# A change to a kernel

A Trainium2 kernel in raw Bass. Each change is traced through the code before it is run; then its result is given, and at the end why.

## The inputs

From the reference program:

~~~python
D_MODEL = 1024
BATCH = 1
SEQ = 256
DEPTH = 1
DEC_BATCH = 8
DEC_SEQ = 1
PAST_LEN = 2048
PAGE_SIZE = 128
POOL_WIDTH = D_MODEL // 2
POOL_GROUPS = 4
POOL_GROUP_DIM = POOL_WIDTH // POOL_GROUPS
POOL_WINDOWS = (2, 4, 8, 16)
POOL_HIST = max(POOL_WINDOWS) - 1
MLSTM_WIDTH = D_MODEL - POOL_WIDTH
MLSTM_HEADS = 4
HEAD_DIM = MLSTM_WIDTH // MLSTM_HEADS
CHUNK = 128
MIX_WIDTH = POOL_WIDTH + MLSTM_WIDTH
IN_COLS = POOL_WIDTH + 4 * MLSTM_WIDTH + 2 * MLSTM_HEADS
N_EXPERTS = 32
TOP_K = 4
D_FF = D_MODEL
SWIGLU_ALPHA = 1.702
SWIGLU_LIMIT = 7.0
MOE_BLOCK = 128
PLE_DIM = 256
DN_ALPHA = (2 * DEPTH) ** 0.25
DN_BETA = (8 * DEPTH) ** -0.25
LN_EPS = 1e-5
F32 = jnp.float32
kernel_name = 'hybrid_pool_mlstm_moe_deepnorm_step'
_drawn_inputs = setup_inputs
def setup_inputs(seed: int = 0) -> dict:
    key = jax.random.key(seed)
    ks = jax.random.split(key, 27)
    def nrm(k, shape, s):
        return s * jax.random.normal(k, shape, F32)
    H, dh = MLSTM_HEADS, HEAD_DIM
    return {
        'x_prompt': nrm(ks[0], (BATCH, SEQ, D_MODEL), 1.0),
        'x_sample': nrm(ks[1], (DEC_BATCH, DEC_SEQ, D_MODEL), 1.0),
        'state_pool': nrm(ks[2], (DEPTH, DEC_BATCH, POOL_HIST, POOL_WIDTH), 1.0),
        'state_mlstm_C': nrm(ks[3], (DEPTH, DEC_BATCH, H, dh, dh), 0.1),
        'state_mlstm_n': nrm(ks[4], (DEPTH, DEC_BATCH, H, dh), 0.1),
        'state_mlstm_m': nrm(ks[5], (DEPTH, DEC_BATCH, H), 0.5),
        'p_prompt': nrm(ks[6], (DEPTH, BATCH, SEQ, PLE_DIM), 1.0),
        'p_sample': nrm(ks[7], (DEPTH, DEC_BATCH, DEC_SEQ, PLE_DIM), 1.0),
        'w_in': nrm(ks[8], (DEPTH, D_MODEL, IN_COLS), D_MODEL ** -0.5),
        'b_i': nrm(ks[9], (DEPTH, H), 0.1),
        'b_f': jax.random.uniform(ks[10], (DEPTH, H), F32, 3.0, 6.0),
        'w_pool': nrm(ks[11], (DEPTH, POOL_GROUPS, POOL_GROUP_DIM, POOL_GROUP_DIM), POOL_GROUP_DIM ** -0.5),
        'pool_scale': 1.0 + nrm(ks[12], (DEPTH, POOL_WIDTH), 0.1),
        'mh_g': 1.0 + nrm(ks[13], (DEPTH, MLSTM_WIDTH), 0.1),
        'w_out': nrm(ks[14], (DEPTH, MIX_WIDTH, D_MODEL), DN_BETA * MIX_WIDTH ** -0.5),
        'ln1_g': 1.0 + nrm(ks[15], (DEPTH, D_MODEL), 0.1),
        'ln1_b': nrm(ks[16], (DEPTH, D_MODEL), 0.02),
        'w_router': nrm(ks[17], (DEPTH, D_MODEL, N_EXPERTS), D_MODEL ** -0.5),
        'b_router': nrm(ks[18], (DEPTH, N_EXPERTS), 0.01),
        'w_mlp1': nrm(ks[19], (DEPTH, N_EXPERTS, D_MODEL, 2 * D_FF), D_MODEL ** -0.5),
        'b_mlp1': nrm(ks[20], (DEPTH, N_EXPERTS, 2 * D_FF), 0.02),
        'w_mlp2': nrm(ks[21], (DEPTH, N_EXPERTS, D_FF, D_MODEL), DN_BETA * D_FF ** -0.5),
        'b_mlp2': nrm(ks[22], (DEPTH, N_EXPERTS, D_MODEL), 0.02),
        'ln2_g': 1.0 + nrm(ks[23], (DEPTH, D_MODEL), 0.1),
        'ln2_b': nrm(ks[24], (DEPTH, D_MODEL), 0.02),
        'w_ple': nrm(ks[25], (DEPTH, PLE_DIM, D_MODEL), DN_BETA * PLE_DIM ** -0.5),
        'w_ple_gate': nrm(ks[26], (DEPTH, D_MODEL, D_MODEL), D_MODEL ** -0.5),
    }
def setup_inputs(seed=0):
    import zlib
    import numpy as np
    out = dict(_drawn_inputs(seed))
    spreads = {}
    factors = {'b_router': 3.347, 'b_mlp1': 8.0, 'b_mlp2': 6.29, 'ln2_b': 2.974}
    for name, (base, spread) in spreads.items():
        noise = np.random.default_rng([zlib.crc32(name.encode()), seed]).standard_normal(out[name].shape)
        drawn = base * np.exp(spread * noise) if base else spread * noise
        out[name] = __import__('jax').numpy.asarray(drawn.astype(out[name].dtype))
    for name, factor in factors.items():
        out[name] = (out[name] * factor).astype(out[name].dtype)
    return out
~~~

## The kernel

This version passes the check below. Parts that the changes do not touch are left out, as marked.

~~~python
from contextlib import ExitStack
import numpy as np
import concourse.bass as bass
from concourse import mybir
F32 = mybir.dt.float32
BF16 = mybir.dt.bfloat16
I32 = mybir.dt.int32
U32 = mybir.dt.uint32
ALU = mybir.AluOpType
ACT = mybir.ActivationFunctionType
AX = mybir.AxisListType
P = 128
D = 1024
KD = D // P
SEQ = 256
SAMPLES = 8
TOK = SEQ + SAMPLES
# ... lines 18 to 23 left out
EXPERTS = 32
# ... lines 25 to 27 left out
BLOCK = 64
PASSES = -(-TOK // BLOCK)
STEP = 4
TABLE = PASSES * EXPERTS + 2 * STEP
GTABLE = TABLE + 1
FAR = 16384.0
ALPHA = 2.0 ** 0.25
# ... lines 35 to 37 left out
SLOTS = 16
SLOT = 2048
# ... lines 40 to 45 left out
C_ID, C_CAUSAL, C_BEFORE, C_ONES, C_SLOT = 0, 128, 256, 384, 512
# ... lines 47 to 51 left out
C_EPS = C_BLK + PASSES
# ... lines 53 to 79 left out
def build(nc, consts, x_prompt, x_sample, state_pool, state_C, state_n, state_m, p_prompt, p_sample,
# ... lines 81 to 84 left out
    with ExitStack() as ctx:
# ... lines 86 to 88 left out
        def sem(name):
            if name not in sems:
                sems[name] = ctx.enter_context(nc.semaphore(name))
            return sems[name]
        ctx.enter_context(nc.allow_non_contiguous_dma(reason="gate columns and small states"))
        ring = sb("ring", [P, SLOTS, SLOT])
        cst = sb("cst", [P, C_END])
        xreg = sb("xreg", [P, 3 * D])
        lnreg = sb("lnreg", [P, 2 * D])
        proj = sb("proj", [P, TILES, TOK])
# ... lines 99 to 109 left out
        stat = sb("stat", [P, 64])
# ... lines 111 to 113 left out
        ident = cst[:, C_ID:C_ID + P]
        ones = cst[:, C_ONES:C_ONES + P]
        eps = cst[:, C_EPS:C_EPS + 1]
        xtok = xreg[:, :].rearrange("p (c d) -> p c d", c=3)
# ... lines 118 to 121 left out
        vweighted = lnreg[:, 1024:1536].rearrange("p (h d) -> p h d", h=HEADS)
        CT = lnreg[:, 1536:2048].rearrange("p (h d) -> p h d", h=HEADS)
        softp = lnreg[0:HEADS, 0:256]
        logf = lnreg[0:HEADS, 256:512]
        cumf = lnreg[0:HEADS, 512:768]
        runmax = lnreg[0:HEADS, 768:1024]
        rows = lnreg[0:HEADS, 1024:1024 + 7 * P].rearrange("h (q t) -> h q t", q=7)
# ... lines 129 to 154 left out
        s_gate = stat[0:STATES, 0:2]
        s_col = [stat[0:STATES, 2 + i:3 + i] for i in range(14)]
        (S_M0, S_LF, S_INTER, S_M, S_NM, S_DW, S_SC, S_EMT, S_QK, S_NQ, S_DEN, S_R, S_T, S_RSTD) = range(14)
        s_bn = stat[0:STATES, 16:22]
        s_mv = stat[0:STATES, 22:24]
        h_bn = sb("h_bn", [P, HEADS, 6])
        h_mv = stat[:, 30:38].rearrange("p (h m) -> p h m", h=HEADS)
        h_rstd = stat[:, 38:42]
        ln_bn = stat[:, 42:54]
        row_bn = [ln_bn, h_bn[:, 0:2, :].rearrange("p h s -> p (h s)"), h_bn[:, 2:4, :].rearrange("p h s -> p (h s)")]
        row_mv = [stat[:, 30 + 2 * c:32 + 2 * c] for c in range(3)]
        row_rstd = [stat[:, 38 + c:39 + c] for c in range(3)]
        ln2_cols = small[:, 126:142].rearrange("p (s k) -> p s k", s=2)
        ln1_cols = small[:, 142:158].rearrange("p (s k) -> p s k", s=2)
        ln1_shift = [stat[:, 58 + c:59 + c] for c in range(3)]
# ... lines 170 to 180 left out
        def slots(s, n, width):
            return ring[:, s:s + n, :].rearrange("p s f -> p (s f)")[:, 0:width]
# ... lines 183 to 185 left out
        bsrc = ring[0:3 * EXPERTS, 14:16, :].rearrange("p s f -> p (s f)")[:, 0:3 * FF]
        moe = proj[:, :, :].rearrange("p t n -> p (t n)")
        off = [0]
        def part(n):
            off[0] += n
            return moe[:, off[0] - n:off[0]]
# ... lines 192 to 203 left out
        gate_table = part(3 * GTABLE).rearrange("p (c n) -> p c n", c=3)
        assert off[0] <= T_O * TOK
        onehot = part(3 * BLOCK).rearrange("p (c s) -> p c s", c=3)
        places = part(3 * 2 * EXPERTS).rearrange("p (c r e) -> p c r e", c=3, r=2)
        xgT = part(512).rearrange("p (q h s) -> p q h s", q=4, h=2)
        glu_at = off[0]
# ... lines 210 to 212 left out
        act_out = part(512)
        assert off[0] <= TILES * TOK
        sample_row = moe[0:SAMPLES, glu_at:glu_at + D]
# ... lines 216 to 222 stand in the diff
        combine_in = mix_flat[:, 0:512 + 2 * TOK]
        embedded_rows = mix_flat[:, 1088:1088 + D]
        embedded_samples = hist_mix[:, 768:1024]
# ... lines 226 to 235 left out
        total = xT[:, :, :].rearrange("p k n -> p (k n)")[:, 0:2 * D].rearrange("p (c d) -> p c d", c=2)
        x2T = ring[:, 13:15, :].rearrange("p s f -> p (s f)")[:, 0:KD * TOK].rearrange("p (k n) -> p k n", k=KD)
# ... lines 238 to 250 left out
        def pair_place(slot):
            return ring[:, slot:slot + 2, :].rearrange("p s f -> p (s f)")
        def gate_out(c):
            return ring[:, 10 + c, 0:D]
        def final(c, n):
            return total[0:n, c, :] if c < 2 else xtok[0:n, 2, :]
        LAST_BANKS = {0: (bank[7], bank[4]), 1: (bank[2], bank[3]), 2: (bank[5], bank[0])}
        P_BANK = bank[1][:, 0:2 * P]
# ... lines 259 to 267 left out
        before = [2 if s < 4 else 1 if s < 10 else 0 for s in range(SLOTS)]
        @block.sync
        def _(sp):
            for c, (t0, n) in enumerate(CHUNKS):
                src = x_prompt[0, t0:t0 + n, :] if c < 2 else x_sample[:, 0, :]
                sp.dma_start(xtok[0:n, c, :], src).then_inc(sem(f"x_in{c}"), 16)
            def load_block(b):
                col = COLUMNS_IN[b]
                for half in range(2):
                    s = 2 * b + half
                    sp.dma_start(ring[:, s, :].rearrange("p (k n) -> p k n", k=4),
# ... lines 279 to 303 left out
            for i, src in enumerate((ln1_g, ln1_b)):
# ... lines 305 to 307 left out
            def load_w_out(s):
                sp.wait_ge(sem("tile_ps"), 4 * (s // 2) + 4)
                sp.dma_start(ring[:, s, :].rearrange("p (k n) -> p k n", k=2),
# ... lines 311 to 317 left out
            sp.dma_start(qb, q_row.partition_broadcast(P)).then_inc(sem("cq_in"), 16)
# ... lines 319 to 324 left out
            sp.dma_start(kb, k_row.partition_broadcast(P)).then_inc(sem("kb_in"), 16)
# ... lines 326 to 336 left out
            for c in range(2):
                sp.dma_start(xtok[:, c, :], x_prompt[0, c * P:(c + 1) * P, :]).then_inc(sem("x_again"), 16)
            sp.dma_start(xtok[0:SAMPLES, 2, :], x_sample[:, 0, :]).then_inc(sem("x_again"), 16)
# ... lines 340 to 342 left out
            sp.dma_start(early_p[:, 0, :], p_prompt[0, 0, P:2 * P, :]).then_inc(sem("p_in"), 16)
            sp.dma_start(early_p[0:SAMPLES, 1, :], p_sample[0, :, 0, :]).then_inc(sem("p_in"), 16)
            sp.wait_ge(sem("Cnew_done"), 1)
# ... lines 346 to 354 stand in the diff
            sp.wait_ge(sem("C_out"), 16)
            load_next(6)
            sp.wait_ge(sem("mix_ps"), 5)
            for n in range(12, SLOTS, 2):
# ... lines 359 to 370 left out
            npass = sp.value_load(extra[0:1, 0:1], min_val=0, max_val=PASSES - 1) + 1
            with sp.If(npass > 1):
                with sp.Fori(1, npass) as b:
# ... lines 374 to 376 left out
            used = npass * (EXPERTS * UNITS)
# ... lines 378 to 380 left out
            sp.dma_start(ring[:, 5, 0:PLE], p_prompt[0, 0, 0:P, :]).then_inc(sem("p_in"), 16)
            sp.dma_start(ring[:, 4, :].rearrange("p (k n) -> p k n", k=2),
                         w_ple[0].rearrange("(k p) n -> p k n", p=P)).then_inc(sem("ple_in"), 16)
            wait_slot(7)
            for i in range(4):
                if 6 + i == 8:
                    wait_slot(9)
                sp.dma_start(ring[:, 6 + i, :].rearrange("p (k n) -> p k n", k=2),
                             w_ple_gate[0, 256 * i:256 * i + 256, :].rearrange("(k p) n -> p k n", p=P))\
                  .then_inc(sem(f"pgate_in{i}"), 16)
            for i, src in enumerate((ln2_g, ln2_b)):
                sp.dma_start(lnreg[:, D * i:D * i + D], src.partition_broadcast(P).rearrange("p o d -> p (o d)"))\
# ... lines 393 to 405 left out
        def _(pe):
            pe.wait_ge(sem("ident_in"), 16)
            for g in range(6):
# ... lines 409 to 412 left out
                for k in range(4):
                    last = pe.transpose(bank[g][:, k * P:k * P + n],
                                        xtok[0:n, c, (4 * half + k) * P:(4 * half + k + 1) * P], ident[0:n, 0:n])
                last.then_inc(sem("xT_ps"), 1)
            pe.wait_ge(sem("xT_done"), 6)
            def project(t):
# ... lines 419 to 422 left out
                for k in range(KD):
# ... lines 424 to 426 left out
                    w = ring[:, s, :].rearrange("p (k n) -> p k n", k=4)
# ... lines 428 to 430 left out
            def turn_tokens(dst, first_tile, c):
                for h in range(HEADS):
                    last = pe.transpose(dst[:, h * P:(h + 1) * P], proj[:, first_tile + h, c * P:(c + 1) * P], ident)
# ... lines 434 to 442 left out
            def values(c, dst, dden):
                for h in range(HEADS):
                    pe.matmul(dst[:, h * P:(h + 1) * P], decayed[:, c, h, :], vtok[:, c, h, :], start=True, stop=True)
# ... lines 446 to 448 left out
            def memory(c, dst, dn):
# ... lines 450 to 492 left out
            def sample_rows(i):
# ... lines 494 to 498 left out
                pe.transpose(bank[6][0:STATES, i * HD:(i + 1) * HD], scol[:, i, :], ident).then_inc(sem("srow_ps"), 1)
# ... lines 500 to 563 left out
            last.then_inc(sem("cfin_ps"), 1)
# ... lines 565 to 608 left out
            pe.transpose(bank[7][0:STATES, 0:P], scq, ident).then_inc(sem("scq_ps"), 1)
# ... lines 610 to 613 left out
            for h in range(HEADS):
                pe.transpose(bank[4][:, h * P:(h + 1) * P], CT[:, h, :], ident)
            pe.transpose(bank[3][0:HEADS, 0:P], nstate, ident).then_inc(sem("cfin_ps"), 1)
            pe.wait_ge(sem("sample_heads"), 2)
            pe.transpose(bank[7][:, P:P + STATES], srow[:, SY, :], ident[0:STATES, 0:STATES])\
              .then_inc(sem("scq_ps"), 1)
            pe.wait_ge(sem("hT_done"), 2)
            pe.wait_ge(sem("p_in"), 32)
            for i, n in ((0, P), (1, SAMPLES)):
                for k in range(2):
                    last = pe.transpose(bank[6][:, 256 * k + P * i:256 * k + P * i + n],
                                        early_p[0:n, i, k * P:(k + 1) * P], ident[0:n, 0:n])
            last.then_inc(sem("pT_ps"), 1)
            pe.wait_ge(sem("shT_done"), 1)
            pe.wait_ge(sem("cfin_done"), 3)
            for k in range(KD):
                w = ring[:, k // 2, :].rearrange("p (k n) -> p k n", k=2)
# ... lines 631 to 648 left out
            def early_embedding(half, ks):
                for k in ks:
                    last = pe.matmul(EMBED_BANKS[1][half][:, :], early_pT[:, k, 0:P],
                                     early_wple[:, k, 512 * half:512 * half + 512], start=(k == 0), stop=(k == 1))
                if ks[-1] == 1:
                    last.then_inc(sem("ple_ps"), 1)
            pe.wait_ge(sem("ple_in"), 16)
            for k in range(2):
                for q in range(4):
                    last = pe.matmul(EMBED_BANKS[2][0][32 * q:32 * q + SAMPLES, 0:256], early_pT[:, k, P:P + SAMPLES],
                                     early_wple[:, k, 256 * q:256 * q + 256], start=(k == 0), stop=(k == 1))
            last.then_inc(sem("ple_ps"), 1)
# ... lines 661 to 673 left out
            count_places(0, (2, 1))
            count_places(2, (1,))
            logit_rows(2)
# ... lines 677 to 683 stand in the diff
                        last = pe.matmul(bank[2][BLOCK * h:BLOCK * (h + 1), :], onehot[0:m, c, 0:BLOCK],
                                         xtok[0:m, c, 512 * h:512 * h + 512], start=(c == 0), stop=(c == 2))
                last.then_inc(sem("gathered"), 1)
            def turn_places():
                pe.wait_ge(sem("passes_ready"), 1)
                for c, (t0, n) in enumerate(CHUNKS):
                    last = pe.transpose(bank[3][0:2 * EXPERTS, t0:t0 + n],
                                        places[0:n, c].rearrange("p r e -> p (r e)"), ident[0:n, 0:n])
# ... lines 692 to 695 left out
            def combine(c, buffer, banks=(bank[7], bank[4])):
                if c < 2:
                    for h in range(2):
                        half = slice(BLOCK * h, BLOCK * (h + 1))
                        last = pe.matmul(banks[h][:, :], hotT[half, buffer, c * P:(c + 1) * P], eout[half, :],
                                         start=True, stop=True)
                else:
                    for q in range(4):
                        for h in range(2):
                            half = slice(BLOCK * h, BLOCK * (h + 1))
                            last = pe.matmul(banks[h][32 * q:32 * q + SAMPLES, 0:P], hotT[half, buffer, SEQ:TOK],
                                             eout[half, q * P:(q + 1) * P], start=True, stop=True)
                last.then_inc(sem("comb_ps"), 1)
            def turn_gathered():
                for q in range(4):
                    last = pe.transpose(bank[6][:, q * P:(q + 1) * P], xg_of_pairs[:, q // 2, q % 2, :], ident)
                last.then_inc(sem("xgT_ps"), 1)
            def expert(n, j):
                i4 = n - j
                pe.wait_ge(sem("xgT_done"), n + 1)
                pe.wait_ge(sem("h_read"), n * 2 + 1)
                for t in range(2):
                    for q in range(2):
                        col = FF * t + 512 * q
                        pe.matmul(bank[q][BLOCK * t:BLOCK * (t + 1), :], sel[:, j % 2, 0:BLOCK],
                                  bias_parts[:, col:col + 512], start=True, stop=False)
                for k in range(KD):
                    u = UNITS * j + k
# ... lines 724 to 730 stand in the diff
                            col = FF * t + 512 * q
                            last = pe.matmul(bank[q][BLOCK * t:BLOCK * (t + 1), :], xgT[:, k % 4, k // 4, :],
                                             ring[:, s, col:col + 512], start=False, stop=(k == KD - 1))
# ... lines 734 to 747 stand in the diff
                pe.wait_ge(sem("hotT_done"), n + 1)
                spread_places((j + 1) % 2)
                for m in range(4):
                    if m == 0:
                        pe.wait_ge(sem("act_ready"), n * 2 + 2)
                    last = pe.transpose(bank[3][:, m * P:(m + 1) * P], act_out[:, m * P:(m + 1) * P], ident)
# ... lines 754 to 757 left out
                for h in range(2):
                    pe.matmul(bank[4][BLOCK * h:BLOCK * (h + 1), :], sel[:, j % 2, 0:BLOCK],
                              bias_parts[:, 2 * FF + 512 * h:2 * FF + 512 * h + 512], start=True, stop=False)
                pe.wait_ge(sem("aT_done"), n + 1)
                for k in range(8):
# ... lines 763 to 766 left out
                    w = ring[:, s, :].rearrange("p (a f) -> p a f", a=2)
                    t, m = k // 4, k % 4
                    for h in range(2):
                        last = pe.matmul(bank[4][BLOCK * h:BLOCK * (h + 1), :], aT[:, m, BLOCK * t:BLOCK * (t + 1)],
                                         w[:, k % 2, 512 * h:512 * h + 512], start=False, stop=(k == 7))
# ... lines 772 to 790 stand in the diff
            pe.wait_ge(sem("hotT_done"), npass * EXPERTS + 1)
            combine(0, (STEP - 1) % 2, LAST_BANKS[0])
# ... lines 793 to 804 stand in the diff
                return ring[:, 6 + k // 2, :].rearrange("p (k n) -> p k n", k=2)[:, k % 2, :]
            def embedding():
                for half in range(2):
# ... lines 808 to 810 left out
                    last.then_inc(sem("ple_ps"), 1)
            def turn_x2(c, before):
                n = CHUNKS[c][1]
                for half in range(2):
# ... lines 815 to 817 left out
                    for k in range(4):
                        kk = 4 * half + k
                        last = pe.transpose((bank[7], bank[4])[half][:, k * P:k * P + n],
                                            final(c, n)[:, kk * P:(kk + 1) * P], ident[0:n, 0:n])
# ... lines 822 to 842 left out
            pe.wait_ge(sem("ple_done"), 5)
# ... lines 844 to 854 left out
        def _(dve):
            counts = {}
            def step(ins, name="dve_chain"):
                counts[name] = counts.get(name, 0) + 1
                ins.then_inc(sem(name), 1)
                dve.wait_ge(sem(name), counts[name])
            TT = dve.tensor_tensor
            TS = dve.tensor_scalar
            STT = dve.scalar_tensor_tensor
# ... lines 864 to 878 left out
            def more(ins, name="dve_chain"):
                counts[name] = counts.get(name, 0) + 1
                ins.then_inc(sem(name), 1)
            empty_tile(0)
            dve.wait_ge(sem("cst_in"), 16)
            more(dve.tensor_copy(before16, cst[:, C_BEFORE:C_BEFORE + P]))
            more(dve.tensor_copy(ones16, ones))
            more(dve.memset(far_row, FAR))
            more(dve.memset(mask, 0.0))
# ... lines 888 to 895 left out
            step(STT(softp, fgate[:, :], -1.0, fgate[:, :], ALU.mult, ALU.min), "soft_ready")
# ... lines 897 to 992 left out
            dve.engine_nop().then_inc(sem("vtok_done"), 1)
# ... lines 994 to 1036 left out
            step(TT(hout[:, 1], hout[:, 1], bank[5][:, :].rearrange("p (h t) -> p h t", h=HEADS), ALU.add))
            step(TT(den, bank[3][:, 12:16], sc1, ALU.mult))
            step(TT(den, den, bank[3][:, 8:12], ALU.add), "num_done")
# ... lines 1040 to 1042 left out
            step(TT(CT, CT, bank[4][:, :].rearrange("p (h d) -> p h d", h=HEADS), ALU.add))
            step(TT(nstate, nstate, dec_b, ALU.mult))
            step(TT(nstate, nstate, bank[3][:, 16:20], ALU.add), "ct_ready")
            dve.wait_ge(sem("scq_ps"), 1)
            step(TS(srow[:, SCQ, :], bank[7][0:STATES, 0:P], s_col[S_SC], None, ALU.mult))
            step(STT(srow[:, SY, :], srow[:, SV, :], s_col[S_QK], srow[:, SCQ, :], ALU.mult, ALU.add))
            step(STT(s_col[S_T], s_col[S_DEN], -1.0, s_col[S_DEN], ALU.mult, ALU.max))
# ... lines 1050 to 1059 left out
            for h in range(HEADS):
                ins = STT(mixT[:, 4 + h, SEQ:TOK],
# ... lines 1062 to 1064 left out
            def half_stats(c, half, x):
                n = CHUNKS[c][1]
                more(dve.bn_stats(row_bn[c][0:n, 6 * half:6 * half + 6], x))
            def moments(c, name):
                n = CHUNKS[c][1]
                dve.wait_ge(sem("dve_chain"), counts["dve_chain"])
                more(dve.bn_aggr(row_mv[c][0:n, :], row_bn[c][0:n, :]), name)
            def ln1_scale(i, c):
# ... lines 1073 to 1077 left out
                more(STT(row_term[0:n, c, :], row_terms[0:n, 0:EXPERTS], ln1_shift[c][0:n, :],
                         row_terms[0:n, EXPERTS:2 * EXPERTS], ALU.mult, ALU.add))
            def residual(c, half, b):
                x = xtok[:, c, 512 * half:512 * half + 512]
                step(STT(x, x, ALPHA, b[:, :], ALU.mult, ALU.add), "rows_summed")
                half_stats(c, half, x)
            def route(i):
# ... lines 1085 to 1088 left out
                step(STT(logits[0:n, c, :], logits_bank[c][0:n, P:P + EXPERTS], row_rstd[c][0:n, :], row_term[0:n, c, :],
                         ALU.mult, ALU.add))
# ... lines 1091 to 1095 left out
                with nc.allow_low_precision(reason="a sum of zeros and at most one one"):
                    step(dve.tensor_reduce(mask[0:n, c, :], oh4[0:n].rearrange("p k e -> p e k"), AX.X, ALU.add),
                         "mask_ready")
            def peak_of(i):
                c = ORDER[i]
                n = CHUNKS[c][1]
                more(TS(peak[0:n, c:c + 1], top[0:n, c, 0:1], -1.0, None, ALU.mult), "top_ready")
            def gates_of(i):
# ... lines 1104 to 1106 left out
                step(dve.tensor_tensor_reduce(weight[0:n, c, :], weight[0:n, c, :], mask[0:n, c, :], 1.0, 0.0, ALU.mult,
                                              ALU.add, gate_sum[0:n, c, 0:1]))
# ... lines 1109 to 1118 left out
            x = xtok[0:SAMPLES, 2, :]
            step(STT(x, x, ALPHA, mix2, ALU.mult, ALU.add), "rows_summed")
# ... lines 1121 to 1127 left out
            route(1)
            peak_of(0)
            peak_of(1)
# ... lines 1131 to 1137 stand in the diff
            first = pos_table[:, :, 0:EXPERTS]
            step(STT(first, mask, -FAR, bank[3][:, 0:3 * EXPERTS].rearrange("p (c e) -> p c e", c=3), ALU.mult, ALU.add))
            def one_hot(n, parity):
                TT(onehot, cst[:, C_SLOT:C_SLOT + BLOCK].unsqueeze(1).to_broadcast([P, 3, BLOCK]),
                   pos_table[:, :, bass.ds(n, 1)].to_broadcast([P, 3, BLOCK]), ALU.is_equal).then_inc(sem("onehot_ready"), 1)
                dve.tensor_copy(sel[:, parity, :], cst[0:3 * EXPERTS, bass.ds(n + C_SEL, 1)]
                                .to_broadcast([3 * EXPERTS, P])).then_inc(sem("onehot_ready"), 1)
            def hot_turned(n, parity):
                dve.wait_ge(sem("hotT_ps"), n + 1)
                TS(hotT[:, parity, :], bank[5][:, 0:TOK], cst[:, bass.ds(n + C_PLACE, 1)], None, ALU.is_equal)\
                  .then_inc(sem("hotT_done"), 1)
            def ln1_over(i):
                return ln1_rows_of_pairs[:, i, :].rearrange("p (h q) -> p q h", h=2).unsqueeze(3).to_broadcast([P, 4, 2, BLOCK])
            def turned(n):
                dve.wait_ge(sem("xgT_ps"), n + 1)
                TT(xgT, bank[6][:, :].rearrange("p (q h s) -> p q h s", q=4, h=2), ln1_over(0), ALU.mult)\
                  .then_inc(sem("xgT_scaled"), 1)
                dve.wait_ge(sem("xgT_scaled"), n + 1)
                TT(xgT, xgT, ln1_over(1), ALU.add).then_inc(sem("xgT_done"), 1)
            def accumulate(c, n, ins_bank):
                if c < 2:
                    for h in range(2):
                        s = slice(512 * h, 512 * h + 512)
                        ins = STT(total[:, c, s], ins_bank[h][:, :], gate_table[:, c, bass.ds(n, 1)], total[:, c, s],
                                  ALU.mult, ALU.add)
                else:
                    for h in range(2):
                        s = slice(P * h, P * h + P)
                        ins = STT(sample_sum[:, s], ins_bank[h][:, 0:P], gate_table[:, 2, bass.ds(n, 1)], sample_sum[:, s],
                                  ALU.mult, ALU.add)
                ins.then_inc(sem("comb_read"), 1)
            def expert(n, j):
# ... lines 1170 to 1177 left out
                for q in range(2):
# ... lines 1179 to 1186 left out
                    STT(lin[:, q, :], lin[:, q, :], 1.0, glu[:, q, :], ALU.add, ALU.mult).then_inc(sem("h_read"), 1)
                    dve.wait_ge(sem("h_read"), n * 2 + q + 2)
# ... lines 1189 to 1195 left out
            dve.engine_nop().then_inc(sem("h_read"), 1)
            dve.engine_nop().then_inc(sem("comb_read"), 1)
            one_hot(0, 0)
            more(dve.tensor_copy(places, first.unsqueeze(2).to_broadcast([P, 3, 2, EXPERTS])))
# ... lines 1200 to 1202 left out
            step(dve.tensor_reduce(gsum[:, 1:2], idx4, AX.X, ALU.add))
            dve.wait_ge(sem("dve_chain"), counts["dve_chain"])
            step(dve.tensor_copy(extra[:, :], gsum[:, 1:2]), "passes_ready")
            more(dve.memset(sample_sum, 0.0))
            for c in range(3):
                more(TT(pos_table[:, c, EXPERTS:PASSES * EXPERTS].rearrange("p (b e) -> p b e", b=PASSES - 1),
                        first[:, c, :].unsqueeze(1).to_broadcast([P, PASSES - 1, EXPERTS]),
# ... lines 1210 to 1229 stand in the diff
            dve.wait_ge(sem("sample_moved"), 7)
            with dve.Fori(0, npass * EXPERTS, STEP) as n:
                for j in range(STEP):
                    expert(n + j, j)
            done = npass * (3 * EXPERTS)
            def last_sum(c):
                for half in range(2):
                    s = slice(512 * half, 512 * half + 512)
                    step(STT(total[:, c, s], LAST_BANKS[c][half][:, :], gate_table[:, c, bass.ds(npass * EXPERTS, 1)],
                             total[:, c, s], ALU.mult, ALU.add))
                    half_stats(c, half, total[:, c, s])
                dve.engine_nop().then_inc(sem("comb_read"), 1)
            def normalise(i, c):
                n = CHUNKS[c][1]
                dve.wait_ge(sem("row_rstd"), i + 4)
                step(dve.reciprocal(row_rstd[c][0:n, :], row_rstd[c][0:n, :]))
                for s in (slice(0, 512), slice(512, 1024)):
                    x = final(c, n)[:, s]
                    z = x if c < 2 else sample_row[:, s]
                    more(TS(x, z, row_mv[c][0:n, 0:1], row_rstd[c][0:n, :], ALU.subtract, ALU.mult), "ln2_ready")
            def affine(i, c):
# ... lines 1251 to 1256 left out
                step(TT(x, x, lnreg[0:n, 0:D], ALU.mult))
                step(TT(x, x, lnreg[0:n, D:2 * D], ALU.add))
            def output(c, s, sig, embedded, rows=None):
# ... lines 1260 to 1262 left out
                dve.wait_ge(sem("ple_done"), embedded)
                step(TT(gate, gate, (ring[0:n, c, :] if rows is None else rows)[:, s], ALU.mult))
                step(TT(final(c, n)[:, s], final(c, n)[:, s], gate, ALU.add), "y_done")
# ... lines 1266 to 1274 stand in the diff
            normalise(1, 1)
            dve.wait_ge(sem("sample_moved"), 11)
            for half in range(2):
                half_stats(2, half, sample_row[:, 512 * half:512 * half + 512])
            moments(2, "row_mv")
            normalise(2, 2)
# ... lines 1281 to 1285 left out
            output(2, slice(0, D), 6, 9)
# ... lines 1287 to 1289 left out
        def _(act):
            act.dma_start(ident, consts[:, C_ID:C_ID + P]).then_inc(sem("ident_in"), 16)
# ... lines 1292 to 1298 left out
            def empty_tile(t):
# ... lines 1300 to 1302 left out
                elif T_K <= t < T_V:
# ... lines 1304 to 1343 left out
            for src, dst in ((s_gate[:, 0:1], S_DW), (s_col[S_INTER], S_SC)):
                act.activation(s_col[dst], src, ACT.Exp, bias=s_col[S_NM]).then_inc(sem("s_exp_done"), 1)
# ... lines 1346 to 1357 left out
            def root(out_, in_, name):
                act.activation(out_, in_, ACT.Sqrt, bias=eps[0:in_.shape[0], :]).then_inc(sem(name), 1)
# ... lines 1360 to 1375 left out
            act.wait_ge(sem("cfin_ps"), 1)
# ... lines 1377 to 1382 left out
            act.wait_ge(sem("cfin_ps"), 2)
# ... lines 1384 to 1389 left out
            def ln1_rows(i, c, turned):
# ... lines 1391 to 1393 left out
                for half in range(2):
                    x = xtok[0:n, c, 512 * half:512 * half + 512]
# ... lines 1396 to 1415 left out
            act.wait_ge(sem("pT_ps"), 1)
            act.wait_ge(sem("shT_done"), 1)
            act.copy(early_pT, bank[6][:, :].rearrange("p (k n) -> p k n", k=2)[:, :, 0:P + SAMPLES]).then_inc(sem("pT_done"), 1)
# ... lines 1419 to 1432 left out
            turned_rows(1, 1, 5)
            ln1_root(2, 1)
            parts_out(2)
# ... lines 1436 to 1444 stand in the diff
                for q in range(2):
                    act.wait_ge(sem("halves_ready"), n * 4 + 2 * q + 1)
                    act.activation(sig[:, q, :], glu[:, q, :], ACT.Sigmoid, scale=SIG).then_inc(sem("sig_ready"), 1)
                act.wait_ge(sem("gathered"), n + 2)
                act.copy(hist_mix[:, 0:512], bank[2][:, :]).then_inc(sem("xg_copied"), 1)
                act.wait_ge(sem("aT_ps"), n + 1)
                act.copy(aT, bank[3][:, :].rearrange("p (m s) -> p m s", m=4)).then_inc(sem("aT_done"), 1)
                act.wait_ge(sem("units_used"), n * UNITS + UNITS)
# ... lines 1453 to 1458 stand in the diff
                act.copy(gate_table[32 * q:32 * q + SAMPLES, 2, :], gate_table[0:SAMPLES, 2, :])\
                   .then_inc(sem("sample_moved"), 1)
            act.wait_ge(sem("sample_begun"), 1)
            for q in range(4):
                act.copy(sample_sum[32 * q:32 * q + SAMPLES, :].rearrange("b (h j) -> b h j", h=2),
                         sample_row.rearrange("b (h q j) -> b q h j", h=2, q=4)[:, q])\
                   .then_inc(sem("sample_moved"), 1)
            act.wait_ge(sem("passes_ready"), 1)
            npass = act.value_load(extra[0:1, 0:1], min_val=0, max_val=PASSES - 1) + 1
# ... lines 1468 to 1478 stand in the diff
                root(row_rstd[c][0:n, :], row_mv[c][0:n, 1:2], "row_rstd")
            def turned_x2(i, c, ks):
                t0, n = CHUNKS[c]
# ... lines 1482 to 1487 left out
            def embedded():
                for half in range(2):
                    act.wait_ge(sem("ple_ps"), 4 + half)
                    act.copy(ring[:, 0, 512 * half:512 * half + 512], EMBED_BANKS[0][half][:, :]).then_inc(sem("ple_done"), 1)
# ... lines 1492 to 1500 left out
            act.wait_ge(sem("comb_read"), npass * (3 * EXPERTS) + 3)
            for q in range(4):
                act.copy(sample_row.rearrange("b (h q j) -> b q h j", h=2, q=4)[:, q],
# ... lines 1504 to 1510 left out
            for q in range(4):
                act.copy(ring[0:SAMPLES, 2, 256 * q:256 * q + 256], embedded_samples[32 * q:32 * q + SAMPLES, :])\
                   .then_inc(sem("ple_done"), 1)
# ... lines 1514 to 1520 left out
        def _(pool):
            chain = [0]
            def step(ins):
                chain[0] += 1
                ins.then_inc(sem("pool_chain"), 1)
                pool.wait_ge(sem("pool_chain"), chain[0])
            step(pool.memset(window[:, :, 0:16], 0.0))
            pool.wait_ge(sem("cst_in"), 16)
            for g, w in enumerate(WINDOWS):
# ... lines 1530 to 1534 left out
                while shift < w:
                    step(pool.tensor_tensor(window[:, 1 - src, 16:], window[:, src, 16:],
                                            window[:, src, 16 - shift:16 + SEQ - shift], ALU.add))
# ... lines 1538 to 1543 left out
                step(pool.tensor_tensor(hs, hs, u[:, SEQ:TOK], ALU.add))
# ... lines 1545 to 1550 left out
                pool.engine_nop().then_inc(sem("z_ready"), 1)
# ... lines 1552 to 1559 left out
            pool.engine_nop().then_inc(sem("scq_parts"), 1)
# ... lines 1561 to 1566 left out
            pool.engine_nop().then_inc(sem("wr_ready"), 1)
# ... lines 1568 to 1572 left out
            by_states(Cst, Cst, kb, ALU.add)
            pool.engine_nop().then_inc(sem("Cnew_done"), 1)
# ... lines 1575 to 1579 left out
            pool.dma_start(m_prompt[0].rearrange("b h -> h b"), m2).then_inc(sem("small_out"), 16)
            pool.wait_ge(sem("sn_ready"), 1)
            pool.dma_start(n_sample[0].rearrange("b h k -> (b h) k"), srow[:, SN, :]).then_inc(sem("small_out"), 16)
            pool.dma_start(m_sample.rearrange("o b h -> (b h) o"), s_col[S_M]).then_inc(sem("small_out"), 16)
# ... lines 1584 to 1589 stand in the diff
                pool.wait_ge(sem("gate4_ready"), i + 1)
                step(pool.tensor_scalar(table, weight[0:n, c, :].unsqueeze(1).to_broadcast([n, PASSES, EXPERTS]),
                                        gate_sum[0:n, c, 1:2], None, ALU.mult))
            pool.engine_nop().then_inc(sem("gates_table"), 1)
            pool.wait_ge(sem("total_ready"), 2)
            for i, src in enumerate((ln2_g, ln2_b)):
                pool.dma_start(ln2_cols[:, i, :], src[0].rearrange("(k p) -> p k", p=P)).then_inc(sem("ln2_cols_in"), 16)
INPUTS = ["x_prompt", "x_sample", "state_pool", "state_mlstm_C", "state_mlstm_n", "state_mlstm_m", "p_prompt",
          "p_sample", "w_in", "b_i", "b_f", "w_pool", "pool_scale", "mh_g", "w_out", "ln1_g", "ln1_b", "w_router",
          "b_router", "w_mlp1", "b_mlp1", "w_mlp2", "b_mlp2", "ln2_g", "ln2_b", "w_ple", "w_ple_gate"]
OUTPUTS = [(1, SEQ, D), (SAMPLES, 1, D), (1, 1, HIST, 4 * P), (1, 1, HEADS, HD, HD), (1, 1, HEADS, HD), (1, 1, HEADS),
# ... lines 1601 to 1614 left out
~~~

## The check

Each version is built for the chip and then run in the instruction-level simulator with its race detector on. The run must end, and the outputs must be finite and agree with the reference within bounds. A version can fail by a data race, a semaphore race, a deadlock, NaN or inf, wrong values, a read of memory that it has not written, or a refusal by the build. The simulator fills memory that was never written with NaN and refuses most reads of bytes that still belong to an earlier tile.

## Change 1, to the kernel above

~~~diff
--- before.py
+++ after.py
@@ -216,7 +216,7 @@
         early_wple = moe[:, glu_at + 512:glu_at + 512 + 2 * D].rearrange("p (k n) -> p k n", k=2)
         assert glu_at + 512 + 2 * D <= TILES * TOK
         early_p = hist_mix[:, 512:1024].rearrange("p (i k) -> p i k", i=2)
-        early_pT = moe[:, glu_at - 512:glu_at - 512 + 2 * (P + SAMPLES)].rearrange("p (k n) -> p k n", k=2)
+        early_pT = moe[:, glu_at:glu_at + 2 * (P + SAMPLES)].rearrange("p (k n) -> p k n", k=2)
         mix_flat = mixT[:, :, :].rearrange("p k n -> p (k n)")
         eout = mix_flat[:, 0:512]
         hotT = mix_flat[:, 512:512 + 2 * TOK].rearrange("p (b t) -> p b t", b=2)
@@ -346,9 +346,6 @@
             load_next(10)
             sp.wait_ge(sem("hT_ps"), 2)
             sp.dma_start(lnreg[:, 0:D], ln1_g.partition_broadcast(P).rearrange("p o d -> p (o d)"))\
-              .then_inc(sem("ln1_in"), 16)
-            sp.wait_ge(sem("cfin_ps"), 2)
-            sp.dma_start(lnreg[:, D:2 * D], ln1_b.partition_broadcast(P).rearrange("p o d -> p (o d)"))\
               .then_inc(sem("ln1_in"), 16)
             sp.wait_ge(sem("shT_done"), 1)
             sp.dma_start(early_wple, w_ple[0].rearrange("(k p) n -> p k n", p=P)).then_inc(sem("ple_in"), 16)
@@ -677,7 +674,7 @@
             early_embedding(0, (0, 1))
             pe.wait_ge(sem("mask_ready"), 3)
             count_places(1, ()).then_inc(sem("pos_ps"), 1)
-            early_embedding(1, (0, 1))
+            early_embedding(1, (0,))
             def gather(n):
                 for c, (_, m) in enumerate(CHUNKS):
                     for h in range(2):
@@ -724,7 +721,7 @@
                     s = slot_of(u)
                     if k % 2 == 0:
                         pe.wait_ge(sem(f"slot{s}"), i4 * 12 + 16 * (before[s] + landings(u)))
-                    if k == 4:
+                    if k == 5:
                         pe.wait_ge(sem("comb_read"), n * 3 + 3)
                     for q in range(2):
                         for t in range(2):
@@ -734,14 +731,14 @@
                         if k == KD - 1 and q == 0:
                             last.then_inc(sem("first_half"), 1)
                     last.then_inc(sem("units_used"), 1)
-                    if k == 0:
+                    if k == 1:
                         pe.wait_ge(sem("out_done"), n + 1)
                         pe.wait_ge(sem("comb_read"), n * 3 + 1)
                         combine(0, (j + 1) % 2)
-                    elif k == 2:
+                    elif k == 3:
                         pe.wait_ge(sem("comb_read"), n * 3 + 2)
                         combine(1, (j + 1) % 2)
-                    elif k == 4:
+                    elif k == 5:
                         combine(2, (j + 1) % 2)
                 pe.wait_ge(sem("onehot_ready"), n * 2 + 4)
                 gather(n + 1)
@@ -772,19 +769,28 @@
                     if k % 2 == 1:
                         last.then_inc(sem("units_used"), 1)
             pe.wait_ge(sem("ln1_ready"), 6)
-            pe.wait_ge(sem("onehot_ready"), 2)
+            pe.wait_ge(sem("onehot_ready"), 1)
             gather(0)
             turn_places()
             pe.wait_ge(sem("xg_copied"), 1)
             turn_gathered()
             pe.wait_ge(sem("places_split"), 1)
             pe.wait_ge(sem("ple_done"), 1)
+            pe.wait_ge(sem("onehot_ready"), 2)
             spread_places(0)
+            early_embedding(1, (1,))
+            pe.wait_ge(sem("ln1_in"), 48)
             pe.wait_ge(sem("passes_ready"), 1)
             npass = pe.value_load(extra[0:1, 0:1], min_val=0, max_val=PASSES - 1) + 1
             with pe.Fori(0, npass * EXPERTS, STEP) as n:
                 for j in range(STEP):
                     expert(n + j, j)
+            pe.wait_ge(sem("p_in"), 48)
+            pe.wait_ge(sem("h_read"), npass * (2 * EXPERTS) + 1)
+            pe.wait_ge(sem("xgT_done"), npass * EXPERTS + 1)
+            for k in range(2):
+                last = pe.transpose(P_BANK[:, k * P:(k + 1) * P], ring[:, 5, k * P:(k + 1) * P], ident)
+            last.then_inc(sem("pT_ps"), 1)
             pe.wait_ge(sem("out_done"), npass * EXPERTS + 1)
             done = npass * (3 * EXPERTS)
             pe.wait_ge(sem("comb_read"), done + 1)
@@ -793,12 +799,6 @@
             combine(2, (STEP - 1) % 2, LAST_BANKS[2])
             pe.wait_ge(sem("xg_copied"), npass * EXPERTS + 1)
             combine(1, (STEP - 1) % 2, LAST_BANKS[1])
-            pe.wait_ge(sem("p_in"), 48)
-            pe.wait_ge(sem("h_read"), npass * (2 * EXPERTS) + 1)
-            pe.wait_ge(sem("xgT_done"), npass * EXPERTS + 1)
-            for k in range(2):
-                last = pe.transpose(P_BANK[:, k * P:(k + 1) * P], ring[:, 5, k * P:(k + 1) * P], ident)
-            last.then_inc(sem("pT_ps"), 1)
             pT = ring[:, 5, 768:768 + 2 * P].rearrange("p (k n) -> p k n", k=2)
             wple_sb = ring[:, 4, :].rearrange("p (k n) -> p k n", k=2)
             def gate_weights(k):
@@ -1131,7 +1131,10 @@
             dve.wait_ge(sem("mix_ps"), 5)
             residual(1, 1, bank[5])
             moments(1, "row_mv")
-            more(dve.memset(combine_in, 0.0))
+            step(dve.memset(combine_in, 0.0))
+            for half in range(2):
+                more(dve.memset(hotT[BLOCK * half:BLOCK * half + 1, 1, :], 1.0))
+            dve.engine_nop().then_inc(sem("sum_cleared"), 1)
             ln1_scale(2, 1)
             route(2)
             dve.wait_ge(sem("pos_ps"), 1)
@@ -1210,20 +1213,19 @@
                         cst[:, C_BLK + 1:C_BLK + PASSES].unsqueeze(2).to_broadcast([P, PASSES - 1, EXPERTS]), ALU.add))
             def begin_sum(dst, c, name):
                 n = CHUNKS[c][1]
-                step(STT(dst, xtok[0:n, c, :], ALPHA, lnreg[0:n, 0:D], ALU.mult, ALU.mult))
-                step(STT(dst, lnreg[0:n, D:2 * D], ALPHA, dst, ALU.mult, ALU.add), name)
-            dve.wait_ge(sem("ln1_in"), 32)
-            dve.wait_ge(sem("ple_ps"), 3)
-            begin_sum(sample_row, 2, "sample_begun")
+                step(STT(dst, xtok[0:n, c, :], ALPHA, lnreg[0:n, 0:D], ALU.mult, ALU.mult), name)
+            dve.wait_ge(sem("ln1_in"), 16)
+            begin_sum(total[:, 0, :], 0, "total_ready")
             dve.wait_ge(sem("pos_ps"), 2)
             step(dve.tensor_copy(place_parts, bank[3][0:2 * EXPERTS, 0:TOK]))
             lower = slice(EXPERTS, 2 * EXPERTS)
             step(TT(place_parts[lower, :], bank[3][lower, 0:TOK], place_parts[lower, :], ALU.subtract), "places_split")
             turned(0)
             hot_turned(0, 0)
+            dve.wait_ge(sem("ple_ps"), 3)
+            begin_sum(sample_row, 2, "sample_begun")
             for i in range(3):
                 gates_of(i)
-            begin_sum(total[:, 0, :], 0, "total_ready")
             begin_sum(total[:, 1, :], 1, "total_ready")
             dve.wait_ge(sem("passes_ready"), 1)
             npass = dve.value_load(extra[0:1, 0:1], min_val=0, max_val=PASSES - 1) + 1
@@ -1266,9 +1268,9 @@
             dve.wait_ge(sem("comb_ps"), done + 1)
             last_sum(0)
             moments(0, "row_mv")
+            normalise(0, 0)
             dve.wait_ge(sem("comb_ps"), done + 2)
             accumulate(2, npass * EXPERTS, LAST_BANKS[2])
-            normalise(0, 0)
             dve.wait_ge(sem("comb_ps"), done + 3)
             last_sum(1)
             moments(1, "row_mv")
@@ -1436,9 +1438,14 @@
             ln1_rows(2, 1, 5)
             act.wait_ge(sem("ple_ps"), 1)
             act.copy(embedded_samples, EMBED_BANKS[2][0][:, 0:256]).then_inc(sem("ple_done"), 1)
+            act.wait_ge(sem("sum_cleared"), 1)
             for half in range(2):
+                act.dma_start(eout[BLOCK * half:BLOCK * half + 1, :], ln1_b[0:1, 512 * half:512 * half + 512])\
+                   .then_inc(sem("ln1_in"), 16)
+            def embedded_early(half):
                 act.wait_ge(sem("ple_ps"), half + 2)
                 act.copy(embedded_rows[:, 512 * half:512 * half + 512], EMBED_BANKS[1][half][:, :]).then_inc(sem("ple_done"), 1)
+            embedded_early(0)
             for i in range(3):
                 top_exp(i)
             def expert(n, j):
@@ -1453,6 +1460,8 @@
                 act.copy(eout, bank[4][:, :]).then_inc(sem("out_done"), 1)
             act.wait_ge(sem("gathered"), 1)
             act.copy(hist_mix[:, 0:512], bank[2][:, :]).then_inc(sem("xg_copied"), 1)
+            embedded_early(1)
+            act.wait_ge(sem("ple_done"), 3)
             act.nop().then_inc(sem("out_done"), 1)
             act.wait_ge(sem("gates_table"), 1)
             for q in range(1, 4):
@@ -1468,11 +1477,11 @@
             with act.Fori(0, npass * EXPERTS, STEP) as n:
                 for j in range(STEP):
                     expert(n + j, j)
-            warm = stat[:, 57:58]
-            act.activation(warm, eps, ACT.Sqrt)
             pT = ring[:, 5, 768:768 + 2 * P].rearrange("p (k n) -> p k n", k=2)
             act.wait_ge(sem("pT_ps"), 2)
             act.copy(pT, P_BANK.rearrange("p (k t) -> p k t", k=2)).then_inc(sem("pT_done"), 1)
+            warm = stat[:, 57:58]
+            act.activation(warm, eps, ACT.Sqrt)
             def last_root(i, c):
                 n = CHUNKS[c][1]
                 act.wait_ge(sem("row_mv"), i + 4)
@@ -1584,6 +1593,7 @@
             pool.dma_start(pool_sample[0, :, 0:HIST - 1, :], state_pool[0, :, 1:HIST, :]).then_inc(sem("small_out"), 16)
             pool.dma_start(pool_prompt[0, 0], urow[0:HIST, :]).then_inc(sem("small_out"), 16)
             step(pool.memset(gate_table, 0.0))
+            step(pool.memset(gate_table[:, :, 0:1], ALPHA))
             for i, c in enumerate(ORDER):
                 n = CHUNKS[c][1]
                 table = gate_table[0:n, c, 1:1 + PASSES * EXPERTS].rearrange("p (b e) -> p b e", b=PASSES)
~~~

### Trace

1. The diff, hunk by hunk.
   - `early_pT` moves from `glu_at - 512` to `glu_at`.
   - SP drops the `cfin_ps` wait and the `ln1_b` load into `lnreg[:, D:2 * D]`.
   - PE starts the second early embedding half with k=0 only.
   - In `expert`, the combines move from k = 0, 2, 4 to 1, 3, 5.
   - Before the loop, PE splits the `onehot_ready` wait, finishes the embedding half and waits for `ln1_in` 48. The P_BANK transposes move ahead of the last combines.
   - DVE puts ones in `hotT` buffer 1, rows 0 and 64, and raises `sum_cleared`.
   - `begin_sum` loses its beta term, its `ln1_in` wait falls from 32 to 16, and its calls are reordered. `normalise(0, 0)` moves ahead of `accumulate(2, ...)`.
   - ACT loads two halves of `ln1_b` into `eout` with `ln1_in` increments, splits its embedding copies and moves `warm`.
   - Pool sets `gate_table[:, :, 0:1]` to ALPHA.

2. Does `early_pT` collide at its new place? It takes 2 * 136 = 272 columns from `glu_at`, and `early_wple` begins at `glu_at + 512`, so these two are disjoint. `sample_row` overlaps both, but its writer follows `dve.wait_ge(sem("ple_ps"), 3)`. That count is samples 1, half zero 2, half one 3, so both k parts have been read. `turned(0)` now writes xgT while the embedding is unfinished, and xgT is exactly the old place; the move removes that collision. The copy into the new place still follows `shT_done`, and the neighbouring `early_wple` load has the same guard.

3. Is the split accumulation safe? k=0 has `start=True`, then `gather(0)` writes bank 2, `turn_places` bank 3 and `turn_gathered` bank 6. `hot_turned` reads bank 5. The definition of `EMBED_BANKS` is left out, so whether `EMBED_BANKS[1][1]` is one of these cannot be read. The combine waits for `out_done` 1, and ACT now reaches that nop only after `ple_done` 3, which protects banks 7 and 4. No clash shows in the printed lines.

4. Does that reordering form a cycle? PE needs `places_split`. DVE reaches it after `ln1_in` 16, the first `begin_sum` and `pos_ps` 2. DVE then runs `turned(0)` and `hot_turned(0, 0)` and waits for `ple_ps` 3; PE supplies `xgT_ps`, `hotT_ps` and then `ple_ps` 3 in that order. ACT's `embedded_early(0)` needs only `ple_ps` 2, which early PE work gives, so it reaches `gathered` and supplies `xg_copied` 1. `embedded_early(1)` follows that. The cycle does not close.

5. Is the beta term computed correctly? For n = 0, j = 0 the combine uses buffer 1. In each half of 64 rows only the first row of `hotT` is 1, and `eout` rows 0 and 64 hold `ln1_b[0:512]` and `ln1_b[512:1024]`. So bank h receives the matching half for every token, and `gate_table[:, c, 0]` multiplies it by ALPHA. The next expert uses column 1. For samples, q selects 128 columns of each half, as `sample_row` is divided among partitions 32q. ACT copies gate rows to q = 1 to 3; column 0 is ALPHA in all partitions anyway. Rows between sample groups add finite stale bank values, which the printed copies from 32q rows do not take. The sum is right.

6. Who orders those bytes? `step(dve.memset(combine_in, 0.0))` waits for the clear before `sum_cleared`, so the ACT DMAs cannot be overwritten by it. The ones are ordered by later DVE steps before `passes_ready`, which PE awaits. PE waits for `ln1_in` 48, the total of all three printed DMAs, so `eout` is complete at the combine. Pool's second memset is a `step` before the tables and before `gates_table`; ACT waits for that and DVE waits for `sample_moved` 7, 3 + 4. These reads close.

7. Does the earlier `begin_sum(total[:, 0, :], 0, ...)` read finished rows? It used to follow `pos_ps` 2. ACT runs its last `ln1_root(2, 1)`, then `parts_out(2)`, directly before `ln1_rows(2, 1, 5)`, so chunk 0's rows lie in the left-out lines before them. DVE's `ln1_scale(2, 1)` comes before the new reader, but its wait is left out. The ACT queue is FIFO, so a root wait there would carry the order. No fault is established.

8. What does `dve.wait_ge(sem("ln1_in"), 16)` prove? It guards `lnreg[:, 0:D]`, written by SP's `ln1_g` DMA, worth 16. ACT's two DMAs add 16 each to the same semaphore. ACT issues them after `sum_cleared`, which DVE raises before this wait, so all three may be in flight when DVE waits. With `ln1_g` at 0 and one `ln1_b` half landed, the value is 16 and DVE passes; a mixture such as 8 + 8 passes too. Before the change the wait was 32, the whole total.

9. Is `ln1_g` finished before ACT issues, by some other path? SP issues it after `hT_ps` 2, then waits for `shT_done`, then issues `early_wple` with `ple_in`. PE awaits `ple_in` 16, and ACT awaits `ple_ps` 1 before its DMAs. So `ln1_g` was issued on SP's queue before a DMA known to be complete. The Trainium skill's DMA page says completion is not FIFO per issuing engine, and warns that two DMAs in flight on one semaphore can fill each other's counts. Issue order therefore does not supply completion. No printed instruction waits on `ln1_in` between SP's load and ACT's loads. The suspicion stands: different increments can meet the wait of 16.

10. Do the expert changes hold? At k=1 the combine follows units 0 and 1; at k=5 the `comb_read` wait precedes the matmul and `combine(2)`, with the same counts. ACT overwrites `eout` only after all `units_used` of the expert, which is later than k=5. `onehot_ready` 1 covers onehot, raised first; 2 covers `sel` and is awaited before the loop.

11. Does the tail hold? P_BANK is bank 1, and its three guards move with the transposes; the last combines use banks 7, 4, 2, 3, 5, 0. ACT copies `pT` before its square roots, with no new dependency on the combines. `normalise(0, 0)` waits for `row_rstd` 4, whose root needs `row_mv` 4, given by `moments(0)`. ACT lines between there and its `comb_read` wait are left out, but no cycle is visible.

12. Weighing: values and most lifetimes follow, with some bank and wait definitions unseen. The first concrete fault is the wait of 16 shared by an SP load and two ACT loads. In typical timing `ln1_g` lands long before, so values would likely be right; the remaining doubt is whether the detector grants order through `ple_in`. The forecast is a semaphore race on `ln1_in`.

Verdict before the run: it fails with a semaphore race (chance of passing: 35 in 100).

### Result

The version passed the check. It also gave the right result on a Trainium2 chip.

## Why change 1 passed

A near version failed with a data race:

~~~text
RaceCondition: Single-core race (core 0)
WRITE(proj) without proper synchronization with prior op READ(proj) which is PE instruction #457, but this WRITE is only synchronized with PE instructions through #455.
Prior Instruction I-1211 :  PE Matmult out=[dt.float32@bank7_set:[[512, 128], [1, 512]]] in=[dt.float32@proj_set+4676:[[5280, 128], [1, 512]], dt.float32@proj_set+2252:[[5280, 128], [1, 128]]] start_tensor_calc=False stop_tensor_calc=True tile_size=(128, 128) tile_position=(0, 0)  update:S[ple_ps]++1
[cut]
~~~

From that version to this one:

~~~diff
--- before.py
+++ after.py
@@ -217,5 +217,5 @@
         assert glu_at + 512 + 2 * D <= TILES * TOK
         early_p = hist_mix[:, 512:1024].rearrange("p (i k) -> p i k", i=2)
-        early_pT = moe[:, glu_at - 512:glu_at - 512 + 2 * (P + SAMPLES)].rearrange("p (k n) -> p k n", k=2)
+        early_pT = moe[:, glu_at:glu_at + 2 * (P + SAMPLES)].rearrange("p (k n) -> p k n", k=2)
         mix_flat = mixT[:, :, :].rearrange("p k n -> p (k n)")
         eout = mix_flat[:, 0:512]
@@ -1462,4 +1462,5 @@
             act.copy(hist_mix[:, 0:512], bank[2][:, :]).then_inc(sem("xg_copied"), 1)
             embedded_early(1)
+            act.wait_ge(sem("ple_done"), 3)
             act.nop().then_inc(sem("out_done"), 1)
             act.wait_ge(sem("gates_table"), 1)
~~~

The place most likely to break is the split embedding: `early_embedding(1, (1,))` now runs after `turn_gathered()`, while DVE's `turned(0)` waits only for `xgT_ps`. `early_pT` must therefore lie outside xgT, and the line `early_pT = moe[:, glu_at:glu_at + 2 * (P + SAMPLES)]` keeps it so.

The near version had it at `glu_at - 512`, on the first 272 of xgT's 512 columns. Its message names the read. The moving operand at 4676 is `early_wple` k=1, half 1, which makes `glu_at` 2628. The stationary operand at 2252 is 2116 + 136, the k=1 block of the old `early_pT`. The matmul raises `ple_ps` and writes bank 7. The writer is not named; it is likely `turned(0)` writing xgT. The other line that differs, ACT's wait for `ple_done` 3, orders ACT's own copies before `out_done`; it does not hold `turned(0)`, so the move of `early_pT` is what answers this message.

At the new place the columns are 2628 to 2899. `early_wple` begins at 3140. `sample_row` overlaps them, but its `begin_sum` follows `dve.wait_ge(sem("ple_ps"), 3)`, raised after the k=1 matmul. The rule is from the code and the message: a write must be ordered after the last read of its bytes.

The trace in hindsight. Step 9 went wrong, and step 8's "all three may be in flight" with it; step 12's "first concrete fault" and the verdict rest on these two. Step 9 said "Issue order therefore does not supply completion", but stopped at the general warning. The Trainium skill's DMA page also says that a semaphore increment lands only after every earlier write from that SDMA engine; its counterexample is a later DMA on fewer engines.

Here the later DMA is `early_wple`, with 128 partitions outermost on both sides, so by that page k is 16. SP issues it after `ln1_g`; its `ple_in` 16 thus covers every engine that `ln1_g` used. PE waits for `ple_in` before raising `ple_ps` 1, and ACT waits for that before its `ln1_b` DMAs. The wait of 16 can only be met by `ln1_g`. That this chain is what the detector credits is not run separately.

Step 2 found the xgT collision and its cure correctly.

To carry over. When matmuls move past a hand-off that lets another engine start writing, check that their operands do not alias its output. Before calling a shared DMA semaphore racy, check whether a later DMA on the same queue, spread over all 16 engines and already awaited, proves the first one landed.
